# A change to a kernel

A Trainium2 kernel in Tile. Each change is traced through the code before it is run; then its result is given, and at the end why.

## The inputs

From the reference program:

~~~python
D_MODEL = 1024
BATCH = 1
SEQ = 1024
DEPTH = 2
GRID_W = 64
CTX_LEN = 256
HD = 64
D_A = D_MODEL // 2
D_B = D_MODEL - D_A
H_A = D_A // (2 * HD)
H_B = D_B // HD
QBLK = 128
WIN_R = 8
WIN_C = 16
ROPE_THETA = 10000.0
D_RNN = D_MODEL
N_RG_BLOCKS = 8
RG_BW = D_RNN // N_RG_BLOCKS
RG_C = 8.0
CONV_RNN = 4
D_FF = ((8 * D_MODEL // 3 + 127) // 128) * 128
CONV_FFN = 3
N_EVEN = (DEPTH + 1) // 2
N_ODD = DEPTH // 2
DEEPNORM_ALPHA = (2 * DEPTH) ** 0.25
DEEPNORM_BETA = (8 * DEPTH) ** -0.25
NORM_EPS = 1e-5
kernel_name = 'hybrid_diffattn_natten_rglru_dit'
_drawn_inputs = setup_inputs
def setup_inputs(seed: int = 0) -> dict:
    key = jax.random.key(seed)
    keys = list(jax.random.split(key, 40))
    f32 = jnp.float32
    def nrm(shape, scale):
        return jax.random.normal(keys.pop(), shape, f32) * scale
    u = jax.random.uniform(keys.pop(), (N_ODD, 2, D_RNN), f32, 0.81, 0.998)
    s = u ** (1.0 / RG_C)
    beta = DEEPNORM_BETA
    return {
        'x': nrm((BATCH, SEQ, D_MODEL), 1.0),
        'c': nrm((BATCH, D_MODEL), 1.0),
        'ctx': nrm((BATCH, CTX_LEN, D_MODEL), 1.0),
        'c_ctx': nrm((D_MODEL,), 1.0),
        'ada_w': nrm((DEPTH, D_MODEL, 6 * D_MODEL), 0.5 * D_MODEL ** -0.5),
        'ada_b': nrm((DEPTH, 6 * D_MODEL), 0.01),
        'ln1_g': 1.0 + nrm((DEPTH, D_MODEL), 0.02),
        'ln1_b': nrm((DEPTH, D_MODEL), 0.02),
        'ln2_g': 1.0 + nrm((DEPTH, D_MODEL), 0.02),
        'ln2_b': nrm((DEPTH, D_MODEL), 0.02),
        'ffn_w_up': nrm((DEPTH, D_MODEL, 2 * D_FF), D_MODEL ** -0.5),
        'ffn_conv_w': nrm((DEPTH, CONV_FFN, 2 * D_FF), CONV_FFN ** -0.5),
        'ffn_conv_b': nrm((DEPTH, 2 * D_FF), 0.01),
        'ffn_w_down': nrm((DEPTH, D_FF, D_MODEL), beta * D_FF ** -0.5),
        'att_w_in': nrm((N_EVEN, D_MODEL, 3 * (D_A + D_B)), D_MODEL ** -0.5),
        'att_w_out': nrm((N_EVEN, D_A + D_B, D_MODEL), beta * (D_A + D_B) ** -0.5),
        'diff_lq1': nrm((N_EVEN, HD), 0.1),
        'diff_lk1': nrm((N_EVEN, HD), 0.1),
        'diff_lq2': nrm((N_EVEN, HD), 0.1),
        'diff_lk2': nrm((N_EVEN, HD), 0.1),
        'diff_subln_g': 1.0 + nrm((N_EVEN, 2 * HD), 0.02),
        'na_rpb': nrm((N_EVEN, H_B, 2 * WIN_R - 1, 2 * WIN_C - 1), 0.02),
        'rnn_w_in': nrm((N_ODD, D_MODEL, 2 * D_RNN), D_MODEL ** -0.5),
        'rnn_conv_w': nrm((N_ODD, CONV_RNN, D_RNN), CONV_RNN ** -0.5),
        'rnn_conv_b': nrm((N_ODD, D_RNN), 0.01),
        'rg_a_param': jnp.log(s) - jnp.log1p(-s),
        'rg_wa': nrm((N_ODD, 2, N_RG_BLOCKS, RG_BW, RG_BW), RG_BW ** -0.5),
        'rg_ba': nrm((N_ODD, 2, N_RG_BLOCKS, RG_BW), 0.01),
        'rg_wx': nrm((N_ODD, 2, N_RG_BLOCKS, RG_BW, RG_BW), RG_BW ** -0.5),
        'rg_bx': nrm((N_ODD, 2, N_RG_BLOCKS, RG_BW), 0.01),
        'rnn_w_out': nrm((N_ODD, D_RNN, D_MODEL), beta * D_RNN ** -0.5),
    }
def setup_inputs(seed=0):
    import zlib
    import numpy as np
    out = dict(_drawn_inputs(seed))
    spreads = {}
    factors = {'ctx': 3.754,
     'ada_b': 5.01,
     'ffn_conv_b': 34.593,
     'diff_lq1': 8.0,
     'diff_lk1': 8.0,
     'diff_lq2': 8.0,
     'diff_lk2': 8.0,
     'diff_subln_g': 52.436,
     'na_rpb': 64.0,
     'rnn_conv_b': 8.0,
     'rg_ba': 64.0,
     'rg_bx': 64.0}
    for name, (base, spread) in spreads.items():
        noise = np.random.default_rng([zlib.crc32(name.encode()), seed]).standard_normal(out[name].shape)
        drawn = base * np.exp(spread * noise) if base else spread * noise
        out[name] = jnp.asarray(drawn.astype(out[name].dtype))
    for name, factor in factors.items():
        out[name] = (out[name] * factor).astype(out[name].dtype)
    return out
~~~

## The kernel

This version passes the check below. Parts that the changes do not touch are left out, as marked.

~~~python
import itertools
from contextlib import ExitStack
import numpy as np
import concourse.bass as bass
import concourse.tile as tile
from concourse import mybir
F32 = mybir.dt.float32
F32R = mybir.dt.float32r
AF = mybir.ActivationFunctionType
ALU = mybir.AluOpType
AX = mybir.AxisListType
PSUM = bass.MemoryType.PSUM
DRAM = bass.MemoryType.DRAM
P = 128
D = 1024
KD = D // P
TL = 1024
TC = 256
T = TL + TC
NT = T // P
NTL = TL // P
GW = 64
DFF = 2816
KF = DFF // P
HF = KF // 2
ALPHA = float(np.float32((2 * 2) ** 0.25))
EPS = 1e-5
LAM0 = 0.8 - 0.6
NEG = -1e30
CHUNKS = ((0, 512), (512, 512), (1024, 256))
LCHUNKS = CHUNKS[:2]
KEEP = 2
KEEP_LAST = 3
FINISH = "VVVVMMDD"
C_LN = 0
C_FC = C_LN + 64
C_RC = C_FC + 352
C_RG = C_RC + 40
C_END = C_RG + 48
class Kernel:
    def __init__(self, nc, tc, es, a):
        self.nc, self.tc, self.a, self.es = nc, tc, a, es
        self.turns = {}
        self.pe_key = self.ld_key = None
        self.rooms = 0
        self.cast = None
        self.ahead = {}
# ... lines 48 to 50 left out
        d = es.enter_context(tc.tile_pool(name="dram", bufs=1, space=DRAM))
        self.qk_s = [d.tile([2, P, T], F32, name=f"qk_s{i}", tag=f"qk_s{i}") for i in range(16)]
        self.v_s = d.tile([NT, P, D], F32, name="v_s", tag="v_s")
        self.att_s = d.tile([KD, P, T], F32, name="att_s", tag="att_s")
        self.g_s = d.tile([KF, P, T], F32, name="g_s", tag="g_s")
        self.tw_s = d.tile([2, HF, 2, P, D], F32, name="tw_s", tag="tw_s")
        self.sa_s = d.tile([2, HF, 2, P, TL], F32, name="sa_s", tag="sa_s")
        self.x_s = [d.tile([NT, P, D], F32, name=f"x_s{i}", tag=f"x_s{i}") for i in range(3)]
        self.gate_s = d.tile([2, 2, KD, 2, P], F32, name="gate_s", tag="gate_s")
        self.r_s = d.tile([KD, P, TL], F32, name="r_s", tag="r_s")
    def pool(self, es, name, bufs, space=bass.MemoryType.SB, **kw):
        return es.enter_context(self.tc.tile_pool(name=name, bufs=bufs, space=space,
                                                  reuse_waits="tile", **kw))
    def ld(self, out, in_):
        i = self.nc.sync.dma_start(out=out, in_=in_)
        if self.ld_key:
            self.in_turn(self.ld_key, i)
        return i
    def st(self, out, in_):
        return self.nc.sync.dma_start(out=out, in_=in_)
    def in_turn(self, key, first, last=None):
        if key in self.turns:
            self.after(first, self.turns[key])
        self.turns[key] = last or first
    def after(self, ins, prev):
        self.tc.add_manual_dep(ins.ins, prev.ins.name, mybir.DependencyInfo(
            mybir.DependencyClass.NoSync, mybir.DependencyReason.DATA), reason="order")
    def split(self, raw, h, l, sub=None):
        self.cast = self.nc.scalar.copy(h, raw)
        return (sub or self.nc.vector).tensor_sub(l, raw, h.bitcast(F32))
    def load_split(self, pool, src, shape, tag, rbufs, bufs, sub=None, cast=None):
        raw = pool.tile(shape, F32, name=tag + "r", tag=tag + "r", bufs=rbufs)
        h = pool.tile(shape, F32R, name=tag + "h", tag=tag + "q", bufs=bufs)
        l = pool.tile(shape, F32R, name=tag + "l", tag=tag + "q", bufs=bufs)
        self.ld(raw, src)
        if cast is None:
            self.split(raw, h, l, sub)
        else:
            cast.tensor_copy(h, raw)
            sub.tensor_sub(l, raw, h.bitcast(F32))
        return h, l
    def weight(self, src, shape=(P, KD, P), sub=None, cast=None):
        return self.load_split(self.ring, src, list(shape), "w", 3, 6, sub or self.nc.gpsimd, cast)
    def mm3(self, out, a, b, first=True, last=True, **kw):
        mm = self.nc.tensor.matmul
        i = mm(out, a[0], b[0], start=first, stop=False, **kw)
        mm(out, a[0], b[1], start=False, stop=False, **kw)
        j = mm(out, a[1], b[0], start=False, stop=last, **kw)
        if self.pe_key:
            self.in_turn(self.pe_key, i, j)
    def bcast_row(self, tile_, row):
        self.ld(tile_, row.to_broadcast([P, row.shape[-1]]))
    def setup(self):
        nc, c, a = self.nc, self.const, self.a
        craw = c.tile([P, KD, 2], F32, name="craw")
        self.ld(craw, a["cc"])
        cs = c.tile([P, KD, 2], F32, name="cs")
        nc.scalar.activation(cs, craw, AF.Silu)
        self.s4 = c.tile([P, KD, 4], F32R, name="s4")
        nc.scalar.copy(self.s4[:, :, 0:2], cs)
        nc.vector.tensor_sub(self.s4[:, :, 2:4], cs, self.s4[:, :, 0:2].bitcast(F32))
        self.sel = c.tile([5, 2], F32, name="sel")
        self.ld(self.sel, a["sel"])
        self.ident = c.tile([P, P], F32, name="ident")
        self.cv = c.tile([P, C_END], F32, name="cv")
        self.mhalf = c.tile([P, 1], F32, name="mhalf")
        nc.gpsimd.memset(self.mhalf, -0.5)
        self.modc = [c.tile([P, 6, KD, 2], F32, name=f"modc{l}") for l in range(2)]
        self.modA = [c.tile([P, KD, 2], F32, name=f"modA{i}") for i in range(3)]
        self.modB = [c.tile([P, KD, 2], F32, name=f"modB{i}") for i in range(3)]
    def setup2(self, tmp):
# ... lines 122 to 124 left out
        lq = tmp.tile([P, 4, 64], F32, name="lq")
        self.ld(lq, a["lqk"].unsqueeze(0).to_broadcast([P, 4, 64]))
        self.gv = c.tile([P, 1], F32, name="gv")
        self.ld(self.gv, a["subln"])
        nc.vector.tensor_scalar_mul(self.gv, self.gv, 1.0 - LAM0)
        lp = tmp.tile([P, 2, 64], F32, name="lp")
        ls = c.tile([P, 2], F32, name="ls")
        self.nlam = c.tile([P, 1], F32, name="nlam")
# ... lines 133 to 137 left out
    def lnv(self, l, which):
        return self.cv[:, C_LN + (l * 4 + which) * 8:C_LN + (l * 4 + which) * 8 + 8]
    def fold(self, i, l_ln, ln, l_mod, sh, sc, n=2):
        nc = self.nc
        g = self.lnv(l_ln, ln).unsqueeze(2).to_broadcast([P, KD, n])
        b = self.lnv(l_ln, ln + 1).unsqueeze(2).to_broadcast([P, KD, n])
        m = self.modc[l_mod]
        A, B = self.modA[i][:, :, :n], self.modB[i][:, :, :n]
        nc.vector.tensor_mul(A, m[:, sc, :, :n], g)
        nc.vector.tensor_mul(B, m[:, sc, :, :n], b)
        nc.vector.tensor_add(B, B, m[:, sh, :, :n])
    def ada(self, pool, jobs, b, apart=False):
        nc = self.nc
        nr = max(2 if l == 0 or part < 2 else 1 for l, part in jobs)
        rows = pool.tile([P, nr, D], F32, name="c_rows")
        self.ld(rows, self.a["c_rows"][:nr].unsqueeze(0).to_broadcast([P, nr, D]))
        nc.scalar.activation(rows, rows, AF.Silu)
        bias = pool.tile([P, 2, 6, KD], F32, name="ada_b")
        self.ld(bias, self.a["ada_b"])
        have = []
        def turned(l, part, k):
            w = self.ring.tile([P, D], F32, name="wr", tag="wr")
            self.ld(w, self.a["ada_w"][l, part, k])
            return w
        for l, part in jobs:
            n = 2 if l == 0 or part < 2 else 1
            assert n <= nr
            sums = pool.tile([P, KD, 2], F32, name="sums", tag="sums", bufs=2)
            for k in range(KD):
                w = have.pop(0) if have else turned(l, part, k)
                if apart:
                    at = jobs.index((l, part)) * KD + k + 1
                    if at < len(jobs) * KD:
                        have.append(turned(*jobs[at // KD], at % KD))
                    if k % 2:
                        yield
                for s in range(n):
                    out = w if s == n - 1 else self.banks(b, w=D)
                    nc.vector.scalar_tensor_tensor(out, w, 1.0, rows[:, s], op0=ALU.mult, op1=ALU.mult,
                                                   accum_out=sums[:, k, s:s + 1])
                if k < KD - 1:
                    yield
            nc.vector.scalar_tensor_tensor(
                self.modc[l][:, part, :, :n], sums[:, :, :n], 1.0 if part in (1, 4) else 0.0,
                bias[:, l, part].unsqueeze(2).to_broadcast([P, KD, n]), op0=ALU.add, op1=ALU.add)
            if part in (2, 5):
                row = (pool.tile([KD, 2, P], F32, name="row", tag="row") if n == 2 else
                       self.ln.tile([P, 512], F32, name="m", tag="m", bufs=2)[:KD, :2 * P].rearrange(
                           "k (s c) -> k s c", s=2))
                ps = self.bank()[:KD, :n * P]
                for s in range(n):
                    nc.tensor.transpose(ps[:, s * P:(s + 1) * P], self.modc[l][:, part, :, s], self.ident)
                nc.scalar.copy(row[:, :n], ps.rearrange("k (s c) -> k s c", s=n))
                self.st(self.gate_s[l, part // 3, :, :n], row[:, :n])
            yield
    def rows_to_channels(self, pool, ps, bias, dsts):
        nc = self.nc
        rows = pool.tile([5, 512], F32, name="ada_rows", tag="ada_rows", bufs=2)
# ... lines 196 to 204 left out
        for i, (dst, part) in enumerate(dsts):
# ... lines 206 to 210 left out
    def alloc_h(self, es, **kw):
        pool = self.pool(es, "h", 1, **kw)
        self.hh = pool.tile([P, KD, T], F32R, name="hh")
        self.hl = pool.tile([P, KD, T], F32R, name="hl")
    def alloc_q(self, es, ctx):
        pool = self.pool(es, "hq", 1, side="right")
        two = lambda name, w=(KD // 2, 512): tuple(pool.tile([P, *w], F32R, name=name + i) for i in "hl")
        self.q = {n: two(n) for n in ("b11", "b21", "b22")}
        self.hc = two("hc", (KD, TC)) if ctx else None
        self.room4 = self.pool(es, "b12", 1, side="right")
        tiles = [self.room4.tile([P, 2, 512], F32R, name="b12", tag=f"b12{k}") for k in range(KD // 2)]
        self.q["b12"] = tuple([t[:, i] for t in tiles] for i in range(2))
        raw = None if ctx else self.pool(es, "raw", 1, side="right")
        self.raw = None if ctx else [raw.tile([P, 2, 512], F32, name="raw", tag=f"raw{k}")
                                     for k in range(KD // 2)]
    def modulate_q(self, ys, t0, fold):
# ... lines 227 to 229 left out
        A, B = self.modA[fold], self.modB[fold]
        for k in range(KD):
# ... lines 232 to 234 left out
            m = (self.raw[k][:, half, c0:c0 + n] if self.raw and k < KD // 2 else
                 self.ln.tile([P, 512], F32, name="m", tag="m", bufs=2)[:, :n])
# ... lines 237 to 243 left out
    def part(self, n, k):
        return tuple(x[k] if isinstance(x, list) else x[:, k] for x in self.q[n])
    def sums(self, es):
        K = range(KD // 2)
        add, sub = self.nc.vector.tensor_add, self.nc.vector.tensor_sub
        pool = self.pool(es, "hq1", 1)
        tiles = {(n, k): pool.tile([P, 2, 512], F32R, name=n, tag=f"{n}{k}")
# ... lines 251 to 255 left out
        tmp = lambda: pool.tile([P, 512], F32, name="tq", tag="tq", bufs=2)
        def plus(t, x, n, k, first, second):
            h, l = (i.bitcast(F32) for i in self.part(n, k))
            first(t, x, h)
            second(t, t, l)
        def minus(n1, n2, k):
            t = tmp()
            if self.raw and n1 == "b12":
                sub(t, self.raw[k][:, 1], self.raw[k][:, 0])
                return t
            h, l = (i.bitcast(F32) for i in self.part(n1, k))
            if self.raw and n2 == "b12":
                sub(t, h, self.raw[k][:, 1])
            else:
                plus(t, h, n2, k, sub, sub)
            add(t, t, l)
            return t
# ... lines 273 to 284 left out
        for k in K:
            t = minus("b21", "t2", k)
            tiles["t4", k] = self.room4.tile([P, 2, 512], F32R, name="t4", tag=f"b12{k}")
# ... lines 288 to 292 left out
    def down_sums(self, pool, l, n, part=slice(None), gap=0):
        sub = self.nc.vector.tensor_sub
        todo = [(k, c) for k in range(HF) for c in range(0, 512, n)][part]
        have = []
        def fetch():
            k, c = todo.pop(0)
            view = lambda ap: ap.rearrange("p (h c) -> p h c", h=2)[:, :, c:c + n]
            if gap:
                xy = (pool or self.ring).tile([P, 2, 2, n], F32, name="tw", tag="room" if pool else "wr")
                x, y = xy[:, 0], xy[:, 1]
            else:
                x, y = (pool.tile([P, 2, n], F32, name="tw", tag=f"tw{i}", bufs=2) for i in range(2))
            self.ld(x, view(self.a["w_dn"][l, k]))
            self.ld(y, view(self.a["w_dn"][l, HF + k]))
            have.append((k, view, x, y))
        fetch()
        yield
        while have:
            for _ in range(gap - 1):
                yield
            k, view, x, y = have.pop(0)
            if not gap and todo:
                fetch()
                yield
            w11, w12, w21, w22 = x[:, 0], x[:, 1], y[:, 0], y[:, 1]
            sub(w11, w12, w11)
            sub(w12, w22, w12)
            self.st(view(self.tw_s[l, k, 0]), x)
            yield
            sub(w22, w22, w11)
            sub(w21, w21, w22)
            self.st(view(self.tw_s[l, k, 1]), y)
            yield
            if gap and todo:
                fetch()
                yield
    def block(self, out, w, c0, cn, more=()):
        more = iter(more)
        for k in range(KD):
            self.mm3(out, (w[0][:, k], w[1][:, k]),
                     (self.hh[:, k, c0:c0 + cn], self.hl[:, k, c0:c0 + cn]), k == 0, k == KD - 1)
            next(more, None)
    def qkv(self, esa):
        nc, a = self.nc, self.a
        with ExitStack() as es:
# ... lines 338 to 341 left out
            with ExitStack() as es1:
                vp = self.pool(es1, "vproj", 1)
                wv = []
                def w_v(half, k):
                    raw = self.ring.tile([P, 512], F32, name="wvr", tag="wr")
                    h = vp.tile([P, 512], F32R, name="wvh", tag=f"wvh{k}")
                    lo = vp.tile([P, 512], F32R, name="wvl", tag=f"wvl{k}")
                    self.ld(raw, a["w_v"][half, k])
                    self.split(raw, h, lo, nc.vector if half else nc.gpsimd)
                    wv.append((h, lo))
                def v_part(half, t, ps, ks):
                    sl = slice(t * P, (t + 1) * P)
                    for k in ks:
                        self.mm3(ps, (hh[:, k, sl], hl[:, k, sl]), wv[8 * half + k], k == 0,
                                 k == KD - 1)
                    if k == KD - 1:
                        v = vp.tile([P, 512], F32, name="v", tag="v", bufs=2)
                        nc.scalar.copy(v, ps)
                        self.st(self.v_s[t, :, half * 512:half * 512 + 512], v)
                self.ld_key, self.pe_key = "start", "start_pe"
                for q in range(4):
                    rows = self.banks(7)
                    for c in range(4):
                        raw = self.sets[0].tile([P, 2, 512], F32, name="ada_raw",
                                                tag=("kh0", "kh1", "kl0", "kl1", "v")[(4 * q + c) % 5])
                        w = [self.ring.tile([P, 2, 512], F32R, name="w" + i, tag="wq", bufs=6)
# ... lines 368 to 386 left out
                    for k in (2 * q, 2 * q + 1):
                        xr = self.sets[0].tile([P, T], F32, name="x_raw",
# ... lines 389 to 418 left out
            with ExitStack() as es1:
                qp = self.pool(es1, "qkproj", 1)
                more = self.ada(qp, [(0, p) for p in (2, 3, 4, 5)] + [(1, 0), (1, 1)], 0)
                cos = qp.tile([P, TL], F32, name="cos")
                sin = qp.tile([P, TL], F32, name="sin")
# ... lines 424 to 428 left out
                for n, i in enumerate((0, 4, 1, 5, 2, 6, 3, 7, 8, 12, 9, 13, 10, 14, 11, 15)):
# ... lines 430 to 440 left out
                    q = qp.tile([P, T], F32, name="q", tag="q", bufs=2)
                    h = qp.tile([P, T], F32R, name="qh", tag="qh")
# ... lines 443 to 449 left out
                    if i < 8:
                        rot = qp.tile([P, TL], F32, name="rot", tag="rot")
# ... lines 452 to 462 left out
    def heads(self, n, out):
# ... lines 464 to 466 left out
        v = pool.tile([P, NT, P], F32, name="v", tag="v")
        out.append((parts, v))
        for m in range(2):
            rows = slice(m * 64, m * 64 + 64)
            qs = pool.tile([P, T], F32R, name="qs", tag=f"qs{m}")
            kh = pool.tile([P, T], F32R, name="kh", tag=f"kh{m}")
            kl = pool.tile([P, T], F32R, name="kl", tag=f"kl{m}")
# ... lines 474 to 480 left out
        self.ld(v, self.v_s[:, :, n * P:(n + 1) * P].rearrange("t p e -> p t e"))
    def dve(self, ins):
        self.in_turn("att_dve", ins)
    def pl(self, ins):
        self.in_turn("att_pool", ins)
    def act(self, *args, **kw):
        self.in_turn("att_act", self.nc.scalar.activation(*args, **kw))
    def mm(self, *args, **kw):
        self.in_turn("att_pe", self.nc.tensor.matmul(*args, **kw))
    def turn(self, out, in_):
        self.in_turn("att_pe", self.nc.tensor.transpose(out, in_, self.ident))
    def room(self):
        self.rooms = self.rooms % 4 + 1
        i = self.rooms - 1
        return (self.pool_p if i < 2 else self.pool_a).tile([P, T], F32, name="p", tag=f"p{i % 2}")
    def scores(self, out, parts, tq, k0, n):
        qs, kh, kl = parts
        q = qs[:, tq:tq + P]
        self.mm(out, q, kh[:, k0:k0 + n], start=True, stop=False)
        self.mm(out, q, kl[:, k0:k0 + n], start=False, stop=True)
    def attention(self):
        with ExitStack() as es:
# ... lines 503 to 505 left out
            units = [(d, h, b) for h in range(4) for b in range(NTL + 1)]
            nd = len(units)
            units += [(n, h, j, m) for h in range(4) for j in range(NTL + 1) for m in range(2)
                      if j < NTL or m == 0]
            steps = [self.first] + [o.unit(*u) for o, *u in units[1:]]
            due = []
            def s(i, n=1):
                if 0 <= i < len(units):
                    for _ in range(n):
                        next(steps[i], None)
            def done(i):
                if 0 <= i < nd and units[i][2] == NTL:
                    due.append((i + (3 if i < nd - 1 else 6), units[i][0].finish(units[i][1])))
            def f(i, n=1):
                if due and due[0][0] <= i:
                    for _ in range(n):
                        if next(due[0][1], 0) == 0:
                            due.pop(0)
                            break
            for i in range(nd):
                last = i == nd - 1
                o, h, b = units[i]
                s(i + 1)
# ... lines 529 to 543 left out
            for i in range(nd, len(units) + 2):
                s(i + 2)
                if i == nd:
                    s(i - 1)
                s(i + 1)
                t = i - 1
                if t >= nd:
                    s(t, 2)
                    f(i, 2)
                if i < len(units):
                    n.ahead(*units[i][1:])
                if 0 <= i - len(units) + 5 < 3:
                    self.weight_ahead(i - len(units) + 5)
                if i == nd:
                    s(nd - 1, 2)
                    done(nd - 1)
                elif t > nd:
                    s(t - 1, 2)
    def weight_ahead(self, k):
        raw = self.ring.tile([P, D], F32, name="wr", tag="wr", bufs=3)
        h, l = (self.ring.tile([P, D], F32R, name="w" + i, tag="wq", bufs=6) for i in "hl")
        self.ld(raw, self.a["w_ao"][k])
        self.act(h, raw, AF.Copy)
        self.dve(self.nc.vector.tensor_sub(l, raw, h.bitcast(F32)))
        self.ahead[k] = h, l
    def turn_out(self, o, blk, scale, bank):
        st = self.pool_a.tile([P, T], F32, name="st", tag="st", bufs=1)
        for g0 in range(0, NT, 4):
            gn = min(4, NT - g0)
            ot = self.banks(next(bank), w=gn * P)
            for i in range(gn):
                self.turn(ot[:, i * P:(i + 1) * P], o[:, g0 + i])
            yield
            self.act(st[:, g0 * P:(g0 + gn) * P], ot, AF.Copy, scale=scale)
            if g0 + 4 >= NT:
                self.st(self.att_s[blk], st)
            yield
    def gates(self, pool, l, which, n):
        out = []
        for s in range(n):
            g = pool.tile([P, D], F32, name=f"g{s}")
            src = self.gate_s[l, which, :, s].unsqueeze(0)
            self.ld(g.rearrange("p (k c) -> p k c", k=KD), src.to_broadcast([P, KD, P]))
            out.append(g)
        return out
    def ln_vecs(self, pool, l, which, name="lnv"):
        out = []
        for i in range(2):
            t_ = pool.tile([P, D], F32, name=f"{name}{i}")
            self.bcast_row(t_, self.a["lnv"][l * 4 + which * 2 + i:l * 4 + which * 2 + i + 1])
            out.append(t_)
        return out
    def ln_tile(self, pool, y, x, last):
        nc = self.nc
        s4 = pool.tile([P, 4], F32, name="s4", tag="s4", bufs=4)
# ... lines 599 to 608 left out
    def modulate(self, ys, t0, fold):
# ... lines 610 to 612 left out
        A, B = self.modA[fold], self.modB[fold]
        sl = slice(t0 * P, t0 * P + n)
        for k in range(KD):
# ... lines 616 to 618 left out
            m = self.ln.tile([P, 512], F32, name="m", tag="m", bufs=2)
# ... lines 620 to 624 left out
    def spare(self, which):
        which = itertools.cycle(which)
        self.bank = lambda: self.banks(next(which))
    def banks(self, i, n=1, w=None):
        return self.pb[:, i * 512:i * 512 + (w or n * 512)]
    def proj_ln(self, src, w, nk, l, which, nt, x_in, x_out, nx, fold, sizes, more=(), held={},
# ... lines 631 to 633 left out
        with ExitStack() as es:
# ... lines 635 to 639 left out
            def fetch(t):
                x = xs[t] = pool.tile([P, D], F32, name="x", tag="x", bufs=4)
                self.ld(x, x_in[t])
                if norm_in is not None:
                    nc.vector.tensor_mul(x, x, gi[0])
                    nc.vector.tensor_add(x, x, gi[1])
            for size in sizes:
# ... lines 647 to 657 left out
                for k in range(nk):
# ... lines 659 to 670 left out
                    else:
                        hl = (self.sets[0].tile([P, T], F32R, name="a", tag=("qs0", "kh0", "kl0")[k % 3])
                              if first else
                              self.aring.tile([P, T], F32R, name="a", tag=f"a{next(self.aslot)}"))
# ... lines 675 to 677 left out
                    else:
                        ar = (self.sets[0].tile([P, 512], F32, name="ar", tag=("qr", "kr", "v")[k % 3])
                              if first else
                              self.aring.tile([P, 512], F32, name="ar", tag="ar", bufs=3))
# ... lines 682 to 712 left out
                def norm(t):
                    self.ln_tile(pool, ys[t], xs.pop(t), False)
                for (t, half), o in zip(group, acc):
                    hs = slice(half * 512, half * 512 + 512)
                    if half == 0:
                        ys[t] = self.ln.tile([P, T], F32, name="y", tag=f"y{t % 5}")[:, :D]
# ... lines 719 to 737 left out
        return left
    def finish_rows(self, x_out, t, y, sums, gb):
        nc = self.nc
        halves = [slice(i * 512, i * 512 + 512) for i in range(2)]
# ... lines 742 to 755 left out
    def chain(self, left):
        while left:
            for _ in left[0]:
                yield
            left.pop(0)
    def conv(self, c, u, cvw):
        nc, n = self.nc, u.shape[-1]
        nc.scalar.activation(c, u, AF.Identity, scale=cvw[:, 1:2], bias=cvw[:, 3:4])
        nc.vector.scalar_tensor_tensor(c[:, 1:], u[:, :n - 1], cvw[:, 0:1], c[:, 1:],
                                       op0=ALU.mult, op1=ALU.add)
        nc.vector.scalar_tensor_tensor(c[:, :n - 1], u[:, 1:], cvw[:, 2:3], c[:, :n - 1],
                                       op0=ALU.mult, op1=ALU.add)
    def quarters(self, j, l, order):
        nc, half = self.nc, KD // 2
        have = {}
        def load(part):
            r = self.ring.tile([P, KD, P], F32, name="wr", tag="wr")
            self.ld(r, self.a["w_up"][l, part * KF + j])
            have[f"a{part + 1}1"], have[f"a{part + 1}2"] = r[:, :half], r[:, half:]
# ... lines 775 to 778 left out
        def parts(x, sub):
            i = next(self.wslot)
            w = (self.ring.tile([P, 2, half, P], F32R, name="wq", tag="wq", bufs=6) if i < 6 else
                 self.aring.tile([P, T], F32R, name="aq", tag=f"a{i - 6}")[:, :D].rearrange(
                     "p (i k c) -> p i k c", i=2, k=half))
            self.split(x, w[:, 0], w[:, 1], sub)
            return w
        def tmp():
            return self.aring.tile([P, 512], F32, name="sq", tag="ar", bufs=3).rearrange(
                "p (k c) -> p k c", k=half)
# ... lines 789 to 792 left out
        def get(n):
            if n not in have and n[0] == "a":
                load(1)
            if n not in have:
                x, y, op = made[n]
                x, y = get(x), get(y)
                have[n] = tmp()
                op(have[n], x, y)
            return have[n]
        for n in order:
            yield n, parts(get(n), dve if n[0] == "a" else pl)
    SEVEN = {"p1": ("a11", "b11"), "p2": ("a12", "b21"), "p6": ("s2", "t2"), "p5": ("s1", "t1"),
             "p7": ("s3", "t3"), "p3": ("s4", "b22"), "p4": ("a22", "t4")}
    AHEAD = 4
    def ffn_up(self, l, nt, left, plain, lanes, jobs=()):
        nc, a = self.nc, self.a
        ctx, n = nt > NTL, nt * P
        left = self.chain(left)
        half = KD // 2
        self.plain = plain
        cg, cv = (["cg"], ["cv"]) if ctx else ([], [])
        seq = [(j, i) for j in range(2) for i in ("g0", "v0")]
        seq += [(j, i) for j in range(2) for i in cg + cv + ["g1", "v1"]]
        seq += [(j, i) for j in range(2, plain) for i in ["g0", "v0"] + cg + cv + ["g1", "v1"]]
        begin = len(seq)
        seq += [(plain, i) for i in ["p1", "p2", "p3"] + cg + ["p5", "p6", "p7"]]
        seq += [(plain + 1, "p1")] + [(plain, i) for i in ["p4"] + cv]
        seq += [(j, i) for j in range(plain + 1, KF)
                for i in ["p1", "p2"] + cg + ["p6", "p5", "p7", "p3", "p4"] + cv][1:]
        ends = lambda j: "v1" if j < plain else "cv" if ctx else "p4"
        wants = lambda i: (("a11", "a12") if i in ("cg", "g0", "g1") else ("a21", "a22")
                           if i in ("cv", "v0", "v1") else self.SEVEN[i][:1])
        with ExitStack() as es:
            self.spare((6, 7))
            more, rooms = self.beside(l, jobs, lambda: room()), []
            def room():
                if not rooms:
                    rooms.append(self.pool(es, "room", 1))
                return rooms[0]
            making, made = {}, {}
            u, c, small, held = {}, {}, {}, {}
            def make(j, names):
                if j == plain + 1 and plain in making:
                    made[plain].update(making[plain])
                if j not in making:
                    order = [w for jj, i in seq if jj == j for w in wants(i)]
                    if j == plain:
                        order[order.index("s4"):order.index("s4")] = ["s1", "s2"]
                    making[j], made[j] = self.quarters(j, l, list(dict.fromkeys(order))), {}
                    next(making[j])
                while not all(i in made[j] for i in names):
                    k, w = next(making[j])
                    made[j][k] = w
            def lane(i):
                return self.ln.tile([P, T], F32, name="lane", tag=f"y{lanes[i]}")
            def copy(ps):
                t_ = self.ln.tile([P, 512], F32, name="m", tag="m", bufs=2)
                nc.scalar.copy(t_, ps)
                return t_
            def chan(j, part):
                at = C_FC + (l * 44 + part * KF + j) * 4
                return self.cv[:, at:at + 4]
            def gate(j):
                if (j, 0) not in c:
                    c[j, 0] = lane(3)
                if ctx and j < plain:
                    self.conv(c[j, 0][:, TL:], self.banks(6 + j % 2)[:, :TC], chan(j, 0))
                self.conv(c[j, 0][:, :TL], u[j, 0][:, :TL], chan(j, 0))
                nc.scalar.activation(c[j, 0][:, :n], c[j, 0][:, :n], AF.Gelu_apprx_tanh)
            def value(j):
                c[j, 1] = lane(4)
                self.conv(c[j, 1][:, :TL], u[j, 1][:, :TL], chan(j, 1))
            def bank(j, i):
                A, B, C = (3 * (j % 2) + b for b in range(3))
                if i in ("cg", "cv"):
                    return self.banks(6 + j % 2)[:, TC * (i == "cv"):][:, :TC]
                if j < plain:
                    at = {"g0": A, "v0": B, "g1": (2, 0, 2)[j], "v1": (5, 1, 5)[j]}[i]
                    return self.banks(3 + at if j == 2 and i[1] == "0" else at)
                if j == plain and i == "p5":
                    return self.banks(B)
                return self.banks({"p1": A, "p6": A, "p7": A, "p4": A, "p2": B, "p5": C, "p3": C}[i])
            def value0(j):
                u[j, 1] = lane(2)
                nc.scalar.copy(u[j, 1][:, :512], held.pop(j))
            def finish(at, j, i):
                A, B, C = (self.banks(3 * (j % 2) + b) for b in range(3))
                X = self.banks(6 + j % 2)
# ... lines 881 to 907 left out
                elif i == "p6":
                    small[j, 2] = copy(A)
                    if j == plain:
# ... lines 911 to 913 left out
                        gate(j)
                elif i == "p5":
                    small[j, 5] = copy(B if j == plain else C)
                elif i == "p7":
                    u[j, 1] = lane(2)
                    nc.vector.tensor_add(u[j, 1][:, 512:TL], A, small.pop((j, 5)))
                elif i == "p3":
                    if j > plain:
                        nc.vector.tensor_add(u[j, 0][:, 512:TL], C, small.pop((j, 2)))
                        gate(j)
                elif i == "p4":
                    nc.scalar.copy(u[j, 1][:, :512], A)
                    value(j)
                elif i == "cv" and j >= plain:
                    self.conv(c[j, 1][:, TL:], X[:, TC:], chan(j, 1))
                if i == ends(j):
                    g = u.pop((j, 0))
                    nc.vector.tensor_mul(g[:, :n], c.pop((j, 0))[:, :n], c.pop((j, 1))[:, :n])
                    u.pop((j, 1))
                    self.st(self.g_s[j, :, :n], g[:, :n])
                    del made[j], making[j]
                    if j >= HF:
                        both.append(g)
                if j >= HF and i == ("p3" if j < KF - 1 else ends(j)):
                    f = room().tile([P, TL], F32, name="f", tag="room") if i == "p3" else lane(4)[:, :TL]
                    self.ld(f, self.g_s[j - HF, :, :TL])
                    other.append(f)
                if j > HF:
                    more_sums(j - HF - 1, i)
            def more_sums(k, i):
                if i not in ("p2", "p6", "p5"):
                    return
                g, f = both[0], other[0]
                a11, a21, a12, a22 = f[:, :512], f[:, 512:TL], g[:, :512], g[:, 512:TL]
                if i == "p2":
                    nc.vector.tensor_add(a22, a21, a22)
                elif i == "p6":
                    nc.vector.tensor_sub(a21, a11, a21)
                    nc.vector.tensor_sub(a11, a22, a11)
                    self.st(self.sa_s[l, k, 1], f)
                else:
                    nc.vector.tensor_sub(a12, a12, a11)
                    self.st(self.sa_s[l, k, 0], g[:, :TL])
                    both.pop(0)
                    other.pop(0)
            sums, made_sums = iter(()), 0
            both, other = [], []
            for at, (j, i) in enumerate(seq):
# ... lines 962 to 965 left out
                if at == 4:
                    for _ in left:
                        pass
                    sums = self.sums(es)
                if i in ("g0", "v0", "g1", "v1"):
                    work = [(w[wn], self.part("b" + bn, k), k) for wn, bn in zip(
                        wants(i), ("11", "21") if i[1] == "0" else ("12", "22")) for k in range(half)]
                elif i in ("cg", "cv"):
                    work = [(w[wants(i)[k // half]], [x[:, k] for x in self.hc], k % half)
                            for k in range(KD)]
                else:
                    wn, hn = self.SEVEN[i]
                    if hn == "t4":
                        for _ in sums:
                            pass
                    work = [(w[wn], self.part(hn, k), k) for k in range(half)]
                begins = i[0] != "p" or i in ("p1", "p2", "p5") or j == plain and i == "p3"
                for at_k, (p, h, k) in enumerate(work):
                    self.mm3(bank(j, i), (p[:, 0, k], p[:, 1, k]), h, at_k == 0 and begins,
# ... lines 985 to 987 left out
                finish(at, j, i)
                if at >= 4 and i not in ("cg", "cv") and (at >= begin or made_sums < 2 * half):
                    next(sums, None)
                    made_sums += 1
                if at >= begin + 9 and i not in ("cg", "cv"):
                    next(more, None)
            for _ in more:
                pass
            def rest():
                for i in ("p2", "p6", "p5"):
                    yield
                    more_sums(KF - 1 - HF, i)
            return rest()
    def beside(self, l, jobs, room):
        if l == 0:
            with ExitStack() as es:
                yield from self.ada(self.pool(es, "up", 1), jobs, 6, True)
            yield from self.down_sums(None, 1, 256, slice(0, 13), 3)
        else:
            yield from self.down_sums(room(), 1, 256, slice(13, None), 4)
    def down(self, l, nt, x_in, x_out, nx, fold, norm_in, rest):
        nc, w = self.nc, self.a["w_dn"][l]
        es = ExitStack()
        pool = self.pool(es, "pj", 1)
        gt = self.gates(pool, l, 1, 1 + (nt > NTL))
        gi = self.ln_vecs(pool, *norm_in, "in")
        gb = None if fold is not None else self.ln_vecs(pool, l, 1)
        ys, xs, sums, left = {}, {}, {}, [rest]
        last = lambda t: fold is None and FINISH[t] in "DM"
        half = lambda i: slice(i * 512, i * 512 + 512)
        H = NTL // 2
        def fetch(t):
            x = xs[t] = pool.tile([P, D], F32, name="x", tag="x", bufs=4 if fold is not None else NTL)
            i = self.ld(x, x_in[t])
            m = nc.vector.tensor_mul(x, x, gi[0])
            if fold is None:
                self.after(i, self.loading)
                self.after(m, self.splitting)
            nc.vector.tensor_add(x, x, gi[1])
        def put(t, i, sums_):
            if t not in ys:
                ys[t] = self.ln.tile([P, T], F32, name="y", tag=f"y{t % 5}")[:, :D]
            nc.vector.tensor_mul(ys[t][:, half(i)], sums_, gt[t >= NTL][:, half(i)])
        def norm(t):
            sums[t] = self.ln_tile(pool, ys[t], xs.pop(t), last(t))
            if t >= nx:
                return
            if fold is not None:
                self.st(x_out[t], ys[t])
            elif last(t):
                self.finish_rows(x_out, t, ys[t], sums[t], gb)
            else:
                left.append(scaled(t))
        def scaled(t):
            y = ys[t]
            nc.vector.tensor_mul(y, y, gb[0])
            yield
            nc.vector.tensor_add(y, y, gb[1])
            self.st(x_out[t], y)
            yield
        def kept(name, u):
            return pool.tile([P, 512], F32, name=name, tag=f"{name}{u}")
        def run(acc, n, a, b, fresh, stop, want=(), keep=0):
            want, before, ready, steps = iter(want), self.chain(left), [], 0
            wide = acc[0][1] is not None
            for k in range(n):
                ar = self.aring.tile([P, 512], F32, name="ar", tag="ar", bufs=3)
                hl = self.aring.tile([P, T], F32R, name="a", tag=f"a{next(self.aslot)}")
# ... lines 1056 to 1061 left out
                else:
                    raw = self.ring.tile([P, 512], F32, name="wr", tag="wr")
                    wq = self.ring.tile([P, 2, 512], F32R, name="wq", tag="wq", bufs=6)
# ... lines 1065 to 1090 left out
        A, B = ([(self.banks(i + s), None, i) for i in range(H)] for s in (0, 4))
# ... lines 1092 to 1104 left out
        p1, p5 = ([kept(n, u) for u in range(H)] for n in ("p1", "p5"))
        for o, _, u in A:
            nc.scalar.copy(p1[u], o)
        run(B, HF, lambda k: g[HF + k, :, r1], lambda k: w[HF + k][:, r1], True, True)
        for o, _, u in B:
# ... lines 1110 to 1113 left out
        for o, _, u in A:
# ... lines 1115 to 1117 left out
        for o, _, u in B:
# ... lines 1119 to 1121 left out
        for o, _, u in B:
# ... lines 1123 to 1128 left out
        for o, _, u in A:
# ... lines 1130 to 1132 left out
        for o, _, u in A:
# ... lines 1134 to 1140 left out
    def rnn(self, left):
        nc, a = self.nc, self.a
        left = self.chain(left)
        es = ExitStack()
        pool = self.pool(es, "rnn", 1)
        ap = self.cv[:, C_RG:C_RG + 16]
        t16 = lambda n: pool.tile([P, 16], F32, name=n)
# ... lines 1148 to 1164 left out
        big = lambda tag, bufs=1, w=T, dt=F32: pool.tile([P, w], dt, name=tag, tag=tag, bufs=bufs)
        px, py, pg = self.banks(0, w=T), self.banks(3, w=TL), self.banks(5, w=T)
        act = nc.scalar.activation
        def turn(*args, **kw):
            self.in_turn("rnn", act(*args, **kw))
        def lane(i, n):
            j = {0: 0, 1: 1, 4: 2}.get(i)
            if j is None and n % 2:
                return big(f"lane{i}")
            if n % 2:
                return self.aring.tile([P, T], F32, name="lane", tag=f"a{j}")
            return self.ln.tile([P, T], F32, name="lane", tag=f"y{i}")
        def dve(ins):
            self.in_turn("rnn_dve", ins)
        def gelu(n):
            yg = lane(4, n)[:, :TL]
            turn(yg, py, AF.Gelu_apprx_tanh)
            return yg
        def gates(n, g, xs, x, yg):
# ... lines 1184 to 1229 left out
            self.st(self.r_s[n], yg)
        def between(more, half, end):
            for k in range(KD):
                if k == KD // 2 - 1 and half or k == KD - 1 and end:
                    next(more)
                yield
        more = iter(())
        held = {}
        self.pe_key = "rnn_pe"
        for n in range(KD):
# ... lines 1240 to 1272 left out
            raw = self.aring.tile([P, 512], F32, name="ar", tag="ar", bufs=3)
            g = [pool.tile([P, 4, P], F32R, name=f"wg{i}", tag=f"wg{i}") for i in range(2)]
# ... lines 1275 to 1278 left out
        def rest():
            with es:
                yield from more
        return rest(), held
    def run(self):
# ... lines 1284 to 1286 left out
        self.pb = self.pool(esa, "banks", 1, PSUM).tile([P, 8 * 512], F32, name="pb")
# ... lines 1288 to 1300 left out
        def begun():
            es0.close()
            self.alloc_q(esh, True)
# ... lines 1304 to 1312 left out
        more, held = self.rnn(left)
        def begun():
            es1.close()
            self.alloc_q(esh, False)
# ... lines 1317 to 1322 left out
class DiffAttention:
    def __init__(self, kn):
        self.kn = kn
        self.heads, self.outs = [], {}
        for _ in kn.heads(0, self.heads):
            pass
        self.next = iter(())
    def ahead(self, h, b):
        kn = self.kn
        if b == 1:
            self.next = kn.heads(h + 1, self.heads)
            next(self.next)
        elif 1 < b < NTL:
            next(self.next, None)
    def unit(self, h, b):
# ... lines 1338 to 1340 left out
        small = lambda name, w: kn.pool_p.tile([P, w], F32, name=name, tag=name, bufs=4)
# ... lines 1342 to 1372 left out
        wT = pool.tile([P, T], F32, name="wT", tag="wT", bufs=4)
        def turn(g):
            pt = kn.banks((6, 7, 6)[g])
            w = min(4, nt * nk - 4 * g)
            for j in range(w):
                kn.turn(pt[:, j * P:(j + 1) * P], p[0][:, (4 * g + j) * P:(4 * g + j + 1) * P])
            return wT[:, 4 * g * P:(4 * g + w) * P], pt[:, :w * P]
# ... lines 1380 to 1385 left out
        if b == 0:
            self.outs[h] = pool.tile([P, NT, P], F32, name="o", tag="o", bufs=2)
        o = self.outs[h]
        rs = pool.tile([P, 2], F32, name="rs", tag="rs", bufs=2)
# ... lines 1390 to 1397 left out
        for t in range(nt):
            sq = pool.tile([P, P], F32, name="sq", tag="sq", bufs=2)
# ... lines 1400 to 1405 left out
    def finish(self, h):
        return self.kn.turn_out(self.outs[h], h, self.kn.gv, itertools.repeat(6))
class NatAttention:
    plan = "hthhtttthht"
    def __init__(self, kn, heads):
        self.kn, self.pool = kn, kn.pool_a
        self.cm = self.pool.tile([P, GW], F32, name="cm")
        kn.ld(self.cm, kn.a["colmask"])
        self.heads, self.bias, self.outs = heads, {}, {}
        self.slot, self.pair = 0, 4
        self.first = self.tables(0)
    def tables(self, pr):
        nc = self.kn.nc
        bt, bi = self.bias[pr] = [], []
        for m in range(2):
            b_ = self.pool.tile([P, 15, GW], F32, name="bt", tag=f"bt{m}", bufs=2)
# ... lines 1422 to 1427 left out
            i_ = self.pool.tile([P, 9, GW], F32, name="bi", tag=f"bi{m}", bufs=2)
# ... lines 1429 to 1433 left out
    def ahead(self, pr, j, m):
        if pr < 3 and (j, m) == (1, 0):
            self.next = {"h": self.kn.heads(5 + pr, self.heads), "t": self.tables(pr + 1)}
        i = 2 * j + m - 2
        if pr < 3 and 0 <= i < len(self.plan):
            next(self.next[self.plan[i]], None)
    @staticmethod
    def window(j):
        return (2 * j - 4, 9, 192) if 2 <= j <= 5 else (0 if j < 2 else 8, 8, 0)
    def unit(self, pr, j, m):
# ... lines 1444 to 1449 left out
        nm, ss, rr = (kn.pool_p.tile([P, 4], F32, name=s, tag=s, bufs=4)[:, :nu] for s in ("nm", "ss", "rr"))
        r0, nr, c0 = self.window(j)
        if j < NTL:
# ... lines 1453 to 1459 left out
            mx = kn.pool_p.tile([P, 2], F32, name="mx", tag="mx", bufs=4)
# ... lines 1461 to 1478 left out
        if m == 0:
            self.rb = pool.tile([P, 4, GW], F32, name="rb", tag="rb", bufs=3)
# ... lines 1481 to 1483 left out
        pT = pool.tile([P, T], F32, name="wT", tag="wT", bufs=4)
# ... lines 1485 to 1498 left out
        if pr not in self.outs:
            self.outs[pr] = pool.tile([P, T], F32, name="o", tag="o", bufs=2)
# ... lines 1501 to 1532 left out
def _blocks(w, n):
    k, c = w.shape
    return np.ascontiguousarray(w.reshape(k // P, P, c // n, n).transpose(2, 1, 0, 3))
def _chan(v):
    v = v.reshape(-1, v.shape[-1] // P, P)
    return v.reshape(-1, P).T
def _layout(inp):
    f = {k: np.asarray(v) for k, v in inp.items()}
    o = {}
    lat, ctx = f["x"][0], f["ctx"][0]
# ... lines 1543 to 1599 left out
    o["cos"] = np.ascontiguousarray(np.tile(np.cos(ang), (2, 1)))
    o["sin"] = np.ascontiguousarray(np.tile(np.sin(ang) * sign, (2, 1)))
    return o
def kernel(**inputs):
# ... lines 1604 to 1608 left out
    a = {n: nc.dram_tensor(n, v.shape, mybir.dt.from_np(v.dtype), kind="ExternalInput").ap()
         for n, v in arrays.items()}
    out = nc.dram_tensor("out", (NTL, P, D), F32, kind="ExternalOutput").ap()
# ... lines 1612 to 1618 left out
~~~

## The check

Each version is built for the chip and then run in the instruction-level simulator with its race detector on. The run must end, and the outputs must be finite and agree with the reference within bounds. A version can fail by a data race, a semaphore race, a deadlock, NaN or inf, wrong values, a read of memory that it has not written, or a refusal by the build. The simulator fills memory that was never written with NaN and refuses most reads of bytes that still belong to an earlier tile. Tile gives a tile its slot at its first write; tiles of one tag take their slots in the order in which the code first writes them, while other ready work may be reordered; a deadlock over slots is found when the kernel is built. The race detector takes semaphore waits and drains, with what follows from them, as order. Queue order serves between TensorE's matmuls and transposes, except in the row-tile case below; on another engine it does not order a compute instruction's write after an earlier compute instruction's read, whatever the distance. It also counts as data races, when nothing orders them, two engines on one PSUM bank and 32-partition quadrant, reads included; two matmuls from different row tiles of one tiling mode into one bank and quadrant; and two Pool instructions in which different Q7 cores both read or both write the same 16 partitions, the cores being counted from each operand's start partition. A wait on an engine's compute instruction covers its earlier compute instructions. Most reads of SBUF or PSUM bytes last written under another tensor's name are refused, padding included.

## Change 1, to the kernel above

~~~diff
--- before.py
+++ after.py
@@ -31,6 +31,7 @@
 LCHUNKS = CHUNKS[:2]
 KEEP = 2
 KEEP_LAST = 3
+EARLY = 5
 FINISH = "VVVVMMDD"
 C_LN = 0
 C_FC = C_LN + 64
@@ -290,8 +291,11 @@
                 es_t.close()
                 self.q["t4"] = tuple([tiles["t4", k][:, i] for k in K] for i in range(2))
             yield
-    def down_sums(self, pool, l, n, part=slice(None), gap=0):
-        sub = self.nc.vector.tensor_sub
+    def down_sums(self, pool, l, n, part=slice(None), gap=0, turn=None):
+        def sub(*args):
+            ins = self.nc.vector.tensor_sub(*args)
+            if turn:
+                turn(ins)
         todo = [(k, c) for k in range(HF) for c in range(0, 512, n)][part]
         have = []
         def fetch():
@@ -509,6 +513,7 @@
                       if j < NTL or m == 0]
             steps = [self.first] + [o.unit(*u) for o, *u in units[1:]]
             due = []
+            sums = self.down_sums(self.pool(es, "tw1", 1), 1, 512, slice(EARLY, None), 0, self.dve)
             def s(i, n=1):
                 if 0 <= i < len(units):
                     for _ in range(n):
@@ -550,6 +555,8 @@
                 if t >= nd:
                     s(t, 2)
                     f(i, 2)
+                if i > nd + 3 and i % 3 == 0:
+                    next(sums, None)
                 if i < len(units):
                     n.ahead(*units[i][1:])
                 if 0 <= i - len(units) + 5 < 3:
@@ -559,6 +566,8 @@
                     done(nd - 1)
                 elif t > nd:
                     s(t - 1, 2)
+            for _ in sums:
+                pass
     def weight_ahead(self, k):
         raw = self.ring.tile([P, D], F32, name="wr", tag="wr", bufs=3)
         h, l = (self.ring.tile([P, D], F32R, name="w" + i, tag="wq", bufs=6) for i in "hl")
@@ -824,7 +833,7 @@
                            if i in ("cv", "v0", "v1") else self.SEVEN[i][:1])
         with ExitStack() as es:
             self.spare((6, 7))
-            more, rooms = self.beside(l, jobs, lambda: room()), []
+            more, rooms = self.beside(l, jobs), []
             def room():
                 if not rooms:
                     rooms.append(self.pool(es, "room", 1))
@@ -934,20 +943,20 @@
                     del made[j], making[j]
                     if j >= HF:
                         both.append(g)
-                if j >= HF and i == ("p3" if j < KF - 1 else ends(j)):
-                    f = room().tile([P, TL], F32, name="f", tag="room") if i == "p3" else lane(4)[:, :TL]
+                if j >= HF and i == (("p3" if ctx else "p4") if j < KF - 1 else ends(j)):
+                    f = room().tile([P, TL], F32, name="f", tag="room") if j < KF - 1 else lane(4)[:, :TL]
                     self.ld(f, self.g_s[j - HF, :, :TL])
                     other.append(f)
                 if j > HF:
                     more_sums(j - HF - 1, i)
             def more_sums(k, i):
-                if i not in ("p2", "p6", "p5"):
+                if i not in when:
                     return
                 g, f = both[0], other[0]
                 a11, a21, a12, a22 = f[:, :512], f[:, 512:TL], g[:, :512], g[:, 512:TL]
-                if i == "p2":
+                if i == when[0]:
                     nc.vector.tensor_add(a22, a21, a22)
-                elif i == "p6":
+                elif i == when[1]:
                     nc.vector.tensor_sub(a21, a11, a21)
                     nc.vector.tensor_sub(a11, a22, a11)
                     self.st(self.sa_s[l, k, 1], f)
@@ -958,6 +967,7 @@
                     other.pop(0)
             sums, made_sums = iter(()), 0
             both, other = [], []
+            when = ("p2", "p6", "p5") if ctx else ("p6", "p5", "p7")
             for at, (j, i) in enumerate(seq):
                 for jj, ii in seq[at:at + self.AHEAD]:
                     make(jj, wants(ii))
@@ -994,17 +1004,15 @@
             for _ in more:
                 pass
             def rest():
-                for i in ("p2", "p6", "p5"):
+                for i in when:
                     yield
                     more_sums(KF - 1 - HF, i)
             return rest()
-    def beside(self, l, jobs, room):
+    def beside(self, l, jobs):
         if l == 0:
             with ExitStack() as es:
                 yield from self.ada(self.pool(es, "up", 1), jobs, 6, True)
-            yield from self.down_sums(None, 1, 256, slice(0, 13), 3)
-        else:
-            yield from self.down_sums(room(), 1, 256, slice(13, None), 4)
+            yield from self.down_sums(None, 1, 256, slice(0, 2 * EARLY), 3)
     def down(self, l, nt, x_in, x_out, nx, fold, norm_in, rest):
         nc, w = self.nc, self.a["w_dn"][l]
         es = ExitStack()
~~~

### Trace

1. Hunks in order.
 - `EARLY = 5`: a new constant.
 - `down_sums`: gains `turn=None`; `sub` becomes a wrapper that issues the subtraction and hands it to `turn`.
 - `attention`, setup: a pool "tw1" on `es` and a generator `sums` over layer 1, n=512, `slice(5, None)`, gap 0, `self.dve`. Touches tags tw0 and tw1, reads `w_dn[1]`, writes DRAM `tw_s[1]`.
 - `attention`, second loop: one `next(sums, None)` when `i > nd + 3 and i % 3 == 0`, and a drain after the loop.
 - `ffn_up`: `beside` loses its room argument. `f` is fetched at "p4" without context and at "p3" with it. The three steps of `more_sums` run at the names in `when`.
 - `rest` iterates over `when`.
 - `beside`: layer 0 does `slice(0, 10)`; layer 1 does nothing.

2. Is every block of `tw_s[1]` still written exactly once? In attention the list is `[(k, 0) for k in range(11)]`, since `range(0, 512, 512)` has one entry. `slice(5, None)` leaves k=5..10, six items. In `beside` n=256 gives 22 entries, and `slice(0, 10)` takes k=0..4 with c=0 and 256. The union is k=0..10, both column halves, with no overlap. The old split was 13 + 9 = 22. Closed.

3. Do the shapes hold at n=512? `view` turns a [P, 1024] block into [P, 2, 512] and takes `[:, :, 0:512]`. With gap 0, x and y are each `[P, 2, n]`, which is 4 KiB per partition. The loads fill both before `w11, w12, w21, w22 = x[:, 0], x[:, 1], y[:, 0], y[:, 1]`. The subtractions are F32 in SBUF from partition 0 on the Vector engine, as before, and elementwise, so the wider piece gives the same numbers. The stores to `tw_s[1, k, 0]` and `[1, k, 1]` cover the whole block.

4. Does the generator finish inside attention? `units` has 4·9 = 36 entries, so nd=36, then 4·17 = 68 more, 104 in all. The second loop runs i=36..105. Calls fall at i=42, 45, ..., 105, which is 22 calls. Yields: one after the first fetch, three for each of five items with another to fetch, two for the last, 18 together; the 19th call ends the generator. `next(sums, None)` tolerates the remaining ones, and the drain loop finds nothing left. The pool closes only with `es`, after that.

5. Can the slots of tw0 and tw1 (two each) lock against the new order edges? Trace: call 1 fetches k=5; call 2 fetches k=6; call 3 subtracts and stores x of k=5; call 4 does y of k=5; call 5 fetches k=7 into the slots of k=5. That load waits for the stores of k=5, which wait for subtractions already traced. `in_turn("att_dve", ins)` adds an edge from each subtraction to the Vector instruction traced before it, so the edges point backwards in the trace, as the slot waits do. A cycle would need some edge to point forward. The last trip, k=10, has no `todo` and fetches nothing. Nothing here blocks.

6. Does the wrapper lose anything? `sub` now returns None. Inside `down_sums` every call is a bare statement, and the NoSync edge replaces no wait: reads after loads and stores after subtractions are still data dependencies on tile accesses. Consecutive dependent subtractions, `sub(w11, w12, w11)` then `sub(w12, w22, w12)`, are tracked too; the Trainium skill warns that the Vector engine's DRAIN alone does not make same-engine reads safe, and no raw path bypasses Tile here.

7. Does space in attention hold 16 KiB more? tw0 and tw1 take 2·2·4 KiB = 16 KiB. The Trainium skill puts about 208 KiB per partition in reach. `attention`, `heads` and `run` are partly left out, so which pools are open with it and their sizes cannot be summed. This stays open as a risk, not a finding.

8. The new `f` timing for layer 1. Is the call without context? `ctx = nt > NTL`; the calls in `run` are left out, though `alloc_q(esh, False)` for the second one suggests NTL tiles. Without context the order for j beyond `plain` is p1, p2, p6, p5, p7, p3, p4. At p4 of j=11: `ends(11)` is "p4", g is multiplied, stored and appended to `both`; then `f` loads `g_s[0]` and is appended to `other`. `if j > HF` is false. At j=12: p6 runs `a22`, p5 the two subtractions and the store of `f`, p7 the `a12` subtraction, the store of g and both pops, with k=0. At p4 of 12 the next pair is appended. So `both[0]` and `other[0]` match.

9. Middle and last. j=16 does k=4 with the pair from j=15. j=21 does k=9 at p6, p5, p7; at p4 `f` takes `lane(4)`, since j = KF-1, after `c.pop((j, 1))` has been read by the product, as the old branch did. `rest` then does k=10 through `when` with three yields, as many as before. g and `f` are `self.ln` tiles there, so closing `es` and its room pool leaves them alone.

10. The single room slot: `f` of j+1 is first written at p4 of j+1, and the last read of the older `f` (a11) is at p7, earlier in the trace. Closed by that order. The layer-1 `tw` tiles that used to share the tag are gone.

11. Does holding g until p7 instead of p5 starve a lane? Lanes 2, 3 and 4 are taken by fixed uses in `value0`, `gate` and `value`; p7 itself writes `lane(2)`. The line that makes `u[j, 0]` is left out. Already g of j had to outlive p2 of j+1 and be read at p6 and p5 while `u[j+1, 0]` was in use before p3, so the two need separate lanes; `u[j+2, 0]` comes after p7 of j+1. No printed line conflicts.

12. With context, `when` is ("p2", "p6", "p5") and `f` is fetched at p3, or at ends for j=21, exactly the old behaviour. `beside` remains a generator through `yield from`, so at layer 1 it ends at the first `next(more, None)`. `room` is now opened at the first `f`, still on the same `es`. `when` is assigned before the loop that calls `finish`.

13. Weighing. No printed line yields a race, cycle, wrong value or stale read. The riskiest new access is the reuse of the tw0/tw1 slots in call 5, closed by the stores traced in calls 3 and 4. The remaining doubt is room for 16 KiB in attention, which would show as a build refusal. The forecast is that the check will be passed.

Verdict before the run: it passes the check (chance of passing: 82 in 100).

### Result

The version passed the check.

## Why change 1 passed

A near version produced NaN or inf:

~~~text
NonfiniteError: att_s_80 has 49152 nan elements, 100%
~~~

From that version to this one:

~~~diff
--- before.py
+++ after.py
@@ -560,6 +560,4 @@
                 if i < len(units):
                     n.ahead(*units[i][1:])
-            for _ in sums:
-                pass
                 if 0 <= i - len(units) + 5 < 3:
                     self.weight_ahead(i - len(units) + 5)
@@ -569,4 +567,6 @@
                 elif t > nd:
                     s(t - 1, 2)
+            for _ in sums:
+                pass
     def weight_ahead(self, k):
         raw = self.ring.tile([P, D], F32, name="wr", tag="wr", bufs=3)
~~~

The tail of the second loop in `attention` is where this could most easily break. `for _ in sums:` must follow the whole body, after `s(t - 1, 2)`. The near version put it, at loop indentation, before `if 0 <= i - len(units) + 5 < 3:`. By the code's indentation that ends the `for i` loop at `n.ahead(...)`, and `weight_ahead`, `s(nd - 1, 2)`, `done(nd - 1)` and `s(t - 1, 2)` become the body of `for _ in sums:`.

That body never runs. `sums` has 18 yields (1, then 3 for each of five items, then 2), and i=42, 45, ..., 105 makes 22 calls, so it ends at the 19th, i=96. The closing steps of the neighbourhood units and, likely, the last head's `finish` are then never traced, so blocks of `att_s` get no store.

The simulator fills unwritten memory with NaN, which fits `att_s_80 has 49152 nan elements, 100%`. The message names no block; 49152 is 128 × 384, likely three token tiles of one block. In the passing version the drain stands last, finds nothing left, and every unit is finished. The new subtractions keep all of `tw_s[1]` written: k=5..10 here, k=0..4 in `beside`.

On a chip. No chip run of this version is shown, and a pass in the simulator leaves that open.

The trace in hindsight. The forecast was right. Steps 2 and 4 decide most of it: 10 of 22 half blocks plus 6 whole ones cover k=0..10, and 18 yields against 22 calls are recounted and hold. Step 4 finds that the drain "finds nothing left" but does not ask what its position does to the loop's tail, the place where the near version broke. Step 7 left space open; the pass settles that 16 KiB fits in the build. Step 8 rested on the calls in `run`, step 11 on the unprinted line that makes `u[j, 0]`; the pass bears out their conclusions in the simulator only. The trace named no fault.

To carry over. When a drain of a helper generator is added near the end of a loop that steps other generators, check by indentation which statements stay in the loop, and count whether the helper is already exhausted there, since anything captured in its body then never runs.
